# Modulated transformer block with attention, recurrent branch and routed experts

A Trainium2 kernel in Tile, and a series of changes to it. Each change is traced through the code, then its result is given.

The kernel streams weights from HBM by sync-queue DMAs into rotating tiles, forms modulation vectors from `c`, and runs the input projections as three F32R matmuls on high and low halves. The `run` driver interleaves these projection jobs with generators for attention, the recurrent branch and the modulation sums. A router then assigns tokens to 32 experts, which are processed as 16 pairs: one-hot matmuls `gather` up to `CAP` = 64 tokens per expert, `gate_up` and `down` run the feed-forward, and the result is added into `x[t]`. A conditional `overflow()` loop handles tokens beyond `CAP`, and a last layer norm writes the output. Tile derives the waits from accesses to tiles, and the slots of each pool tag bound how far loads and prefetches run ahead.

## The inputs

The reference program's inputs, by name, type and shape:

~~~text
x: float32 [1, 256, 2048]
c: float32 [1, 2048]
w_ada: float32 [1, 2048, 12288]
b_ada: float32 [1, 12288]
w_in: float32 [1, 2048, 9744]
conv_w: float32 [1, 4, 3072]
swa_sinks: float32 [1, 16]
gdn_a_log: float32 [1, 8]
gdn_dt_bias: float32 [1, 8]
gdn_norm_w: float32 [1, 128]
w_proj_a: float32 [1, 1024, 2048]
w_proj_b: float32 [1, 1024, 2048]
w_out: float32 [1, 2048, 2048]
ln1_g: float32 [1, 2048]
ln1_b: float32 [1, 2048]
w_router_group: float32 [1, 2048, 4]
b_router_group: float32 [1, 4]
w_router_expert: float32 [1, 2048, 32]
b_router_expert: float32 [1, 32]
w_gate_up: float32 [1, 32, 2048, 1024]
w_down: float32 [1, 32, 512, 2048]
ln2_g: float32 [1, 2048]
ln2_b: float32 [1, 2048]
~~~

## The kernel

This version passes the check below. Parts that the changes do not touch are left out, as marked.

~~~python
import math
from contextlib import ExitStack
import concourse.bass as bass
import concourse.tile as tile
from concourse import mybir
from concourse.bass import ds
from concourse._compat import with_exitstack
F32 = mybir.dt.float32
F32R = mybir.dt.float32r
AF = mybir.ActivationFunctionType
ALU = mybir.AluOpType
AX = mybir.AxisListType
PSUM = bass.MemoryType.PSUM
P = 128
D = 2048
KT = D // P
S = 256
NT = S // P
CH = 64
HQ = 16
GH = 8
HG = 4
NE = 32
EPG = 8
NGRP = 4
FF = 512
CAP = 64
ALPHA = 2.0 ** 0.25
LN_EPS = 1e-5
RMS_EPS = 1e-6
NW1 = 4
LATE = 6
NW2 = 7
PER = (1.5, 1.5, 1.3, 0.7)
ADA = (0.3, 1.0, 1.0, 0.8, 0.6, 0.3)
_C = {}
# ... lines 37 to 41 left out
CW = _o
_S = {}
# ... lines 44 to 48 left out
SW = _o
@with_exitstack
def tile_block(ctx: ExitStack, tc: tile.TileContext, A: dict, out: bass.AP, dbg=None, upto=99):
    nc = tc.nc
    V, SC, G, T = nc.vector, nc.scalar, nc.gpsimd, nc.tensor
    MUL, ADD, SUB = ALU.mult, ALU.add, ALU.subtract
    cp = ctx.enter_context(tc.tile_pool(name="cp", bufs=1))
    wp = ctx.enter_context(tc.tile_pool(name="wp", bufs=4))
    def wload(src):
        w = wp.tile([P, 2048], F32, tag="w", name="w")
        nc.sync.dma_start(w, src)
        return w
    def dump(name, ap):
        if dbg is not None:
            dbg(name, ap)
    cst = cp.tile([P, CW], F32, name="cst")
    sml = cp.tile([P, SW], F32, name="sml")
    rows = cp.tile([20, 512], F32, name="rows")
    nc.scalar.dma_start(sml, A["small"])
    nc.scalar.dma_start(cst, A["cst"])
    nc.scalar.dma_start(rows[0:4, :], A["b24"][4:8, :])
    nc.scalar.dma_start(rows[4:20, :], A["lnr"])
    def C(n):
        o, w = _C[n]
        return cst[:, o:o + w]
    def SM(n):
        o, w = _S[n]
        return sml[:, o:o + w]
    ident, ones = C("ident"), C("ones")
    epsl = cp.tile([P, 1], F32, name="epsl")
    epsr = cp.tile([P, 1], F32, name="epsr")
    G.memset(epsl, LN_EPS)
    G.memset(epsr, RMS_EPS)
    def ln_stats(src, nm):
        st = cp.tile([P, 4, 6], F32, tag="st", name=f"st{nm}", bufs=2)
        for j in range(4):
            V.bn_stats(st[:, j, :], src[:, j * 512:(j + 1) * 512])
        mv = cp.tile([P, 2], F32, tag="mv", name=f"mv{nm}", bufs=4)
        V.bn_aggr(mv, st)
        rs = cp.tile([P, 1], F32, tag="rs", name=f"rs{nm}", bufs=4)
        SC.activation(rs, mv[:, 1:2], AF.Sqrt, bias=epsl)
        V.reciprocal(rs, rs)
        return mv[:, 0:1], rs
    def ln_affine(dst, src, mu, rs, g, b, cols):
        V.scalar_tensor_tensor(dst[:, cols], src[:, cols], mu, g[:, cols], op0=SUB, op1=MUL)
        V.scalar_tensor_tensor(dst[:, cols], dst[:, cols], rs, b[:, cols], op0=MUL, op1=ADD)
    csil = cp.tile([P, KT], F32, name="csil")
    SC.activation(csil, SM("c"), AF.Silu)
    crep = cp.tile([P, KT, 32], F32, name="crep")
    V.tensor_copy(crep, csil.unsqueeze(2).to_broadcast([P, KT, 32]))
    sh2c = cp.tile([P, KT], F32, name="sh2c")
    sc2c = cp.tile([P, KT], F32, name="sc2c")
    R = "right"
    pre = ExitStack()
    up = ExitStack()
    ps_w = pre.enter_context(tc.tile_pool(name="ps_w", bufs=2, space=PSUM))
    ps_a = pre.enter_context(tc.tile_pool(name="ps_a", bufs=1, space=PSUM))
    ps_g = pre.enter_context(tc.tile_pool(name="ps_g", bufs=5, space=PSUM))
    r1 = pre.enter_context(tc.tile_pool(name="r1", bufs=1, side=R))
    gd = up.enter_context(tc.tile_pool(name="gd", bufs=1, side=R))
    r2 = up.enter_context(tc.tile_pool(name="r2", bufs=1, side=R))
    def pg(nm):
        return ps_g.tile([P, 512], F32, tag="g", name=nm)
    def spread(p, src, q):
        n = src.shape[0]
        T.matmul(p, ident[:n, q:q + 1].to_broadcast([n, p.shape[0]]), src, start=True, stop=True)
    def ada_first():
        pa = ps_a.tile([P, 512], F32, tag="ada", name="ada1")
        for k in range(KT):
            w = wload(A["w_ada"][k * P:(k + 1) * P, D:2 * D])
            for j in range(4):
                T.matmul(pa[32 * j:32 * j + 32, :], crep[:, k, :], w[:, 512 * j:512 * j + 512],
                         start=(k == 0), stop=False)
        for j in range(4):
            T.matmul(pa[32 * j:32 * j + 32, :], ident[:20, j:j + 1].to_broadcast([20, 32]), rows,
                     start=False, stop=True)
        mr = cp.tile([P, 512], F32, tag="mr", name="mr1")
        SC.copy(mr, pa)
        mod_cols(mr, sc1c, 1.0)
    mrs = {}
    def ada_steps(which):
        for i in which:
            acc = r1.tile([P, D], F32, tag="acc", name=f"acc{i}")
            G.memset(acc, 0.0)
            nc.scalar.dma_start(acc[0:1, :], A["b24"][4 * i:4 * i + 4, :].rearrange("(o a) b -> o (a b)", o=1))
            for k in range(KT if i < 5 else KT - LATE):
                w = wload(A["w_ada"][k * P:(k + 1) * P, i * D:(i + 1) * D])
                for hf in range(2):
                    hc = slice(hf * 1024, (hf + 1) * 1024)
                    V.scalar_tensor_tensor(acc[:, hc], w[:, hc], csil[:, k:k + 1], acc[:, hc], op0=MUL, op1=ADD)
                    yield
            pa = ps_a.tile([P, 512], F32, tag="ada", name=f"ada{i}")
            late = range(KT - LATE, KT) if i == 5 else ()
            for j in range(4):
                T.matmul(pa[32 * j:32 * j + 32, :], ones[:, :32], acc[:, 512 * j:512 * j + 512],
                         start=True, stop=not late)
            for k in late:
                yield
                w = wload(A["w_ada"][k * P:(k + 1) * P, i * D:(i + 1) * D])
                for j in range(4):
                    T.matmul(pa[32 * j:32 * j + 32, :], crep[:, k, :], w[:, 512 * j:512 * j + 512],
                             start=False, stop=(k == KT - 1))
            mr = cp.tile([P, 512], F32, tag="mr2" if i == 2 else "mr", name=f"mr{i}")
            SC.copy(mr, pa)
            mrs[i] = mr
            if i in (0, 3, 4):
                mod_cols(mr, {0: sh1c, 3: sh2c, 4: sc2c}[i], float(i == 4))
            yield
    ada = ada_steps((2, 3, 4, 5))
    def mod_cols(mr, dst, add1):
        p = pg("mc")
        for m in range(4):
            T.transpose(p[:, m * P:(m + 1) * P], mr[:, m * P:(m + 1) * P], ident)
        src = p.rearrange("p (m j r) -> p j m r", m=4, j=4)[:, :, :, 0]
        V.tensor_scalar(dst.rearrange("p (j m) -> p j m", j=4), src, 1.0, float(add1), op0=MUL, op1=ADD)
    uh = r2.tile([P, KT, S], F32R, name="uh")
    ul = r2.tile([P, KT, S], F32R, name="ul")
    sh1c = cp.tile([P, KT], F32, name="sh1c")
    sc1c = cp.tile([P, KT], F32, name="sc1c")
    xT = r1.tile([P, KT, S], F32, tag="M0", name="xT")
    for t in range(NT):
        x0 = wp.tile([P, D], F32, tag="w", name=f"x0{t}")
        nc.sync.dma_start(x0, A["x"][t * P:(t + 1) * P, :])
        mu, rs = ln_stats(x0, f"a{t}")
        V.tensor_scalar(x0, x0, mu, rs, op0=SUB, op1=MUL)
        for kq in range(4):
            p = pg(f"xt{t}{kq}")
            for k in range(4):
                T.transpose(p[:, k * P:(k + 1) * P], x0[:, (4 * kq + k) * P:(4 * kq + k + 1) * P], ident)
            SC.copy(xT[:, 4 * kq:4 * kq + 4, t * P:(t + 1) * P], p.rearrange("p (k s) -> p k s", k=4))
    def fold(add):
        for k in range(KT):
            if add:
                if k % 2:
                    SC.activation(xT[:, k, :], xT[:, k, :], AF.Identity, bias=sh1c[:, k:k + 1],
                                  scale=sc1c[:, k:k + 1])
                else:
                    V.tensor_scalar(xT[:, k, :], xT[:, k, :], sc1c[:, k:k + 1], sh1c[:, k:k + 1], op0=MUL, op1=ADD)
                SC.copy(uh[:, k, :], xT[:, k, :])
                V.tensor_tensor(ul[:, k, :], xT[:, k, :], uh[:, k, :].bitcast(F32), op=SUB)
            else:
                SC.activation(uh[:, k, :], xT[:, k, :], AF.Copy, scale=sc1c[:, k:k + 1])
                V.scalar_tensor_tensor(ul[:, k, :], xT[:, k, :], sc1c[:, k:k + 1], uh[:, k, :].bitcast(F32),
                                       op0=MUL, op1=SUB)
    ada_first()
    fold(False)
    def split(w, n=1024):
        h = r1.tile([P, n], F32R, tag="wh", name="wh", bufs=3)
        lo = r1.tile([P, n], F32R, tag="wl", name="wl", bufs=2)
        SC.copy(h, w)
        V.tensor_tensor(lo, w, h.bitcast(F32), op=SUB)
        return h, lo
    def mm3(p, a, b, first, last):
        T.matmul(p, a[0], b[0], start=first, stop=False)
        T.matmul(p, a[0], b[1], start=False, stop=False)
        T.matmul(p, a[1], b[0], start=False, stop=last)
    jobs, held = [], {}
    def pieces(todo):
        for m, use in todo:
            st = {}
            def prep(hf, m=m, st=st):
                if hf == 0:
                    st["w"] = wload(A["w_in"][m])
                return split(st["w"][:, hf * 1024:(hf + 1) * 1024])
            def fin(sp, hf, m=m, st=st, use=use):
                h, lo = sp
                if hf == 0:
                    st["p"] = ps_w.tile([P, 512], F32, tag="ws", name=f"ws{m}")
                p = st["p"]
                for k in range(8):
                    kk = slice(k * P, (k + 1) * P)
                    K = 8 * hf + k
                    mm3(p[:, :S], (h[:, kk], lo[:, kk]), (uh[:, K, :], ul[:, K, :]), K == 0, K == KT - 1)
                    if k % 2 and k < 7:
                        yield
                if hf:
                    use(p[:, :S])
            for hf in range(2):
                jobs.append((lambda hf=hf, prep=prep: prep(hf), lambda sp, hf=hf, fin=fin: fin(sp, hf)))
    def run(chain=None, per=1.0, adas=0.0, steps=None, drain=True, split_at=None):
        c = a = 0.0
        held.setdefault("n", None)
        if held["n"] is None:
            held["n"] = jobs[0][0]()
        todo = jobs[:split_at] if split_at else list(jobs)
        for i, (_, fin) in enumerate(todo):
            cur, held["n"] = held["n"], (jobs[i + 1][0]() if i + 1 < len(jobs) else None)
            sub = fin(cur)
            for _ in range(4):
                c += per / 4
                while chain is not None and c >= 1.0:
                    c -= next(chain, None) or 1.0
                a += adas / 4
                while a >= 1.0:
                    next(steps if steps is not None else ada, None)
                    a -= 1.0
                next(sub, None)
            for _ in sub:
                pass
        del jobs[:len(todo)]
        if drain and chain is not None:
            for _ in chain:
                pass
    def hilo(h, lo, src):
        SC.copy(h, src)
        V.tensor_tensor(lo, src, h.bitcast(F32), op=SUB)
    beta = gd.tile([P, NT, GH], F32, name="beta")
    cum = gd.tile([P, NT, GH], F32, name="cum")
    ecum = gd.tile([P, NT, GH], F32, name="ecum")
    kdw = gd.tile([P, NT, GH], F32, name="kdw")
    dec = gd.tile([P, 2 * NT, GH], F32, name="dec")
    def gates():
        gg = gd.tile([P, NT, GH], F32, name="gg")
        baT = gd.tile([16, S], F32, name="baT")
# ... lines 263 to 275 left out
        e1 = gd.tile([P, NT, GH], F32, name="e1")
        d1 = gd.tile([P, NT, GH], F32, name="d1")
        l1 = gd.tile([P, NT, GH], F32, name="l1")
        zz = gd.tile([P, NT, GH], F32, name="zz")
        ea = gd.tile([P, GH], F32, name="ea")
# ... lines 281 to 315 left out
    U = NT * HG
    g0s = [None, None]
    o_t = [None, None]
    def conv_todo(gi):
        g0s[gi] = r2.tile([P, 16, S], F32, tag=f"X{2 - gi}", name=f"G0{gi}")
        def use(m, ps):
            mi = 12 * gi + m
            y = g0s[gi][:, m, :]
            SC.activation(y, ps, AF.Copy, scale=conv[:, mi, 3:4])
            for sft in (1, 2, 3):
                V.scalar_tensor_tensor(y[:, sft:], ps[:, :S - sft], conv[:, mi, 3 - sft:4 - sft], y[:, sft:],
                                       op0=MUL, op1=ADD)
            if m % 4 == 3:
                SC.activation(g0s[gi][:, m - 3:m + 1, :], g0s[gi][:, m - 3:m + 1, :], AF.Silu)
        return [(20 + 12 * gi + m, lambda ps, m=m: use(m, ps)) for m in range(12)]
    def gdn(gi):
# ... lines 332 to 335 left out
        g1 = r1.tile([P, 1024 + 7 * 512], F32, tag="G1", name=f"G1{gi}")
        vt = g1[:, 0:1024].rearrange("p (t h d) -> p t h d", t=NT, h=HG)
        b5 = [g1[:, 1024 + 512 * j:1536 + 512 * j] for j in range(7)]
        def u3(ap):
            return ap.rearrange("p (u i) -> p u i", u=U)
        def ub(ap):
            return ap.unsqueeze(1).to_broadcast([P, U, 64])
        nn = gd.tile([P, 2, NT, HG], F32, tag="nn", name=f"nn{gi}")
        rn = gd.tile([P, 2, NT, HG], F32, tag="rn", name=f"rn{gi}", bufs=2)
        scr = gd.tile([P, P], F32, tag="scr", name=f"scr{gi}")
# ... lines 346 to 357 left out
        wj = gd.tile([P, NT, HG], F32, tag="wj", name=f"wj{gi}")
        wk = gd.tile([P, NT, HG], F32, tag="wk", name=f"wk{gi}")
# ... lines 360 to 370 left out
        cg = gd.tile([P, NT, HG], F32, tag="cg", name=f"cg{gi}")
# ... lines 372 to 402 left out
        lev = C("lev").rearrange("p (l i) -> p l i", l=6)
        def each(dst, L, Rr):
            for u in range(U):
                for c in range(2):
                    r = slice(64 * c, 64 * c + 64)
                    T.matmul(u3(dst)[r, u, :], u3(L)[r, u, :], Rr(u)[r, :], start=True, stop=True)
# ... lines 409 to 427 left out
        o = gd.tile([P, NT, HG, P], F32, tag="o", name=f"o{gi}", bufs=2)
# ... lines 429 to 470 left out
        ssq = gd.tile([P, NT, HG], F32, tag="ssq", name=f"ssq{gi}")
        rq = gd.tile([P, NT, HG], F32, tag="rq", name=f"rq{gi}")
# ... lines 473 to 486 left out
    def attn_todo():
        def to(i):
            return lambda ps: SC.copy(a0[:, i, :], ps)
        return [(i, to(i)) for i in range(12)]
    def attn_bias():
        shr1 = gd.tile([P, KT, 32], F32, name="shr1")
        V.tensor_copy(shr1, sh1c.unsqueeze(2).to_broadcast([P, KT, 32]))
        bc = gd.tile([P, 4], F32, name="bc")
        for q in (2, 0, 1):
# ... lines 496 to 503 left out
            bs = gd.tile([P, 512], F32, tag="bs", name=f"bs{q}")
# ... lines 505 to 519 left out
    def attn_soft(kv):
# ... lines 521 to 531 left out
        mx = r2.tile([P, NT, 4], F32, tag="mx", name=f"mx{kv}", bufs=2)
# ... lines 533 to 538 left out
        nm = r2.tile([P, NT, 4], F32, tag="nm", name=f"nm{kv}", bufs=2)
        es = r2.tile([P, NT, 4], F32, tag="es", name=f"es{kv}", bufs=2)
# ... lines 541 to 549 left out
        sm_ = r2.tile([P, NT, 4], F32, tag="sm", name=f"sm{kv}", bufs=2)
# ... lines 551 to 567 left out
    def attn_out(g):
        for h in range(4):
            po = pg(f"po{g}{h}")
            for half in range(2):
# ... lines 572 to 575 left out
                PT = r2.tile([P, 384], F32, tag="PT", name=f"PT{kv}{h}", bufs=2)
# ... lines 577 to 583 left out
    def attn():
        at["P"] = r1.tile([P, 3, 1536], F32, tag="G1", name="attP")
        oo = r1.tile([P, 2, 8, S], F32R, tag="M0", name="oA")
        oh[0], ol[0] = oo[:, 0], oo[:, 1]
        for g in range(2):
            yield from attn_soft(2 * g)
            yield from attn_soft(2 * g + 1)
            yield from attn_out(g)
    def seq(*gens):
        for x in gens:
            yield from x
    a0 = r2.tile([P, KT, S], F32, tag="X1", name="a0")
# ... lines 596 to 605 left out
    szT = gd.tile([P, 8, S], F32, name="szT")
    def tz(j):
        def f(ps):
            SC.copy(szT[:, j, :], ps)
            if j == 7:
                SC.activation(szT, szT, AF.Silu)
        return f
# ... lines 613 to 617 left out
    mga = r2.tile([P, KT, S], F32, tag="X2", name="mga")
    mh = ml = None
    def proj_todo(ab, use):
        late = []
        for m in range(KT):
            st = {}
            def sig(ps, m=m, st=st):
                st["g"] = gd.tile([P, S], F32, tag="gt", name=f"gt{ab}_{m}", bufs=3)
                SC.activation(st["g"], ps, AF.Sigmoid)
            def prep(m=m):
                if m % 2 == 0:
                    wpj[0] = wload(A["w_pab"][8 * ab + m // 2])
                return split(wpj[0][:, (m % 2) * 1024:(m % 2 + 1) * 1024])
            def fin(sp, m=m, st=st):
                h, lo = sp
                p = ps_w.tile([P, 512], F32, tag="ws", name=f"pp{ab}{m}")
                for k in range(8):
                    kk = slice(k * P, (k + 1) * P)
                    mm3(p[:, :S], (h[:, kk], lo[:, kk]), (oh[ab][:, k, :], ol[ab][:, k, :]), k == 0, k == 7)
                    if k % 2 and k < 7:
                        yield
                use(m, p[:, :S], st["g"])
# ... lines 640 to 644 left out
    def use_a(m, p, gt):
        V.tensor_tensor(mga[:, m, :], p, gt, op=MUL)
    def use_b(m, p, gt):
        V.tensor_tensor(gt, p, gt, op=MUL)
        V.tensor_tensor(gt, mga[:, m, :], gt, op=ADD)
        hilo(mh[:, m, :], ml[:, m, :], gt)
    proj_todo(0, use_a)
    run(gdn(1), PER[3], ADA[3])
    def out_b():
        oo = r2.tile([P, 2, 8, S], F32R, tag="X1", name="oB")
        oh[1], ol[1] = oo[:, 0], oo[:, 1]
        for j in range(8):
            p = pg(f"ot{j}")
            for t in range(NT):
                T.transpose(p[:, t * P:(t + 1) * P], o_t[j // HG][:, t, j % HG, :], ident)
            V.scalar_tensor_tensor(szT[:, j, :], p[:, :S], SM("nw"), szT[:, j, :], op0=MUL, op1=MUL)
            hilo(oh[1][:, j, :], ol[1][:, j, :], szT[:, j, :])
            yield
    mh = r1.tile([P, KT, S], F32R, tag="M0", name="mh")
    ml = r1.tile([P, KT, S], F32R, tag="G1", name="ml")
# ... lines 665 to 667 left out
    mo = ctx.enter_context(tc.tile_pool(name="mo", bufs=1, reuse_waits="tile"))
    x = [mo.tile([P, D], F32, name=f"x{t}") for t in range(NT)]
    for t in range(NT):
        nc.sync.dma_start(x[t], A["x"][t * P:(t + 1) * P, :])
    wm1 = ctx.enter_context(tc.tile_pool(name="wm1", bufs=NW1, reuse_waits="tile"))
    rwx = ExitStack()
    rw = rwx.enter_context(tc.tile_pool(name="rw", bufs=1, side=R, reuse_waits="tile"))
    ahead = []
    def load_ahead():
        n = len(ahead)
        w = wm1.tile([P, 2048], F32, tag="w1", name="w1")
        nc.sync.dma_start(w, A["w_gu"][(n % 2) * 8 + n // 2])
        ahead.append(w)
# ... lines 681 to 685 left out
                def prep(hf, c=c, q=q, st=st):
                    if hf == 0:
                        st["w"] = wload(A["w_out"][4 * c + q])
                        if q == 3 and c in (0, 1):
                            load_ahead()
                    return split(st["w"][:, hf * 1024:(hf + 1) * 1024])
# ... lines 692 to 707 left out
    sb = mo.tile([P, NT, 4, 6], F32, name="sb")
    sx = mo.tile([P, NT, 4, 6], F32, name="sx")
    g2b = mo.tile([P, D], F32, name="g2b")
    xh = [mo.tile([P, D], F32, name=f"xh{t}") for t in range(NT)]
    L = mo.tile([P, NT, 36], F32, name="L")
    br = rw.tile([P, 36], F32, name="br")
    ncs = rw.tile([P, 36], F32, name="ncs")
    ws = rw.tile([P, KT, 36], F32, name="ws")
    gc = [rw.tile([P, 512], F32, tag="gc", name=f"gc{c}", bufs=2) for c in range(4)]
    l1 = []
    def g1_row(c):
        p = ps_w.tile([P, 512], F32, tag="ws", name=f"g1{c}")
        spread(p, mrs[2], 32 * c)
        SC.copy(gc[c], p)
    def router_prep():
        wr = SM("wr").rearrange("p (k c) -> p k c", k=KT)
        mod2 = rw.tile([P, KT, 2], F32, name="mod2")
# ... lines 725 to 727 left out
        pb = ps_w.tile([P, 512], F32, tag="ws", name="pbr")
        for k in range(KT):
            T.matmul(pb[:36, 0:2], wr[:, k, :], mod2[:, k, :], start=(k == 0), stop=(k == KT - 1))
        rc = rw.tile([36, 2], F32, name="rcol")
        V.tensor_copy(rc, pb[:36, 0:2])
        pb = ps_w.tile([P, 512], F32, tag="ws", name="pbr2")
# ... lines 734 to 738 left out
    def g2_rows():
        for c in range(4):
            p = ps_w.tile([P, 512], F32, tag="ws", name=f"g2{c}")
            spread(p, mrs[5], 32 * c)
            SC.copy(g2b[:, c * 512:(c + 1) * 512], p)
    def evac(c, ps):
        cs = slice(c * 512, (c + 1) * 512)
        for t in range(NT):
            mt = rw.tile([P, 512], F32, tag="mt", name=f"mt{c}{t}", bufs=2)
# ... lines 748 to 752 left out
        if c == 0:
            for q in (0, 4):
                w = wm1.tile([P, D], F32, tag="w1", name=f"l1{q}")
# ... lines 756 to 764 left out
    def both(sv, nm):
        mv = mo.tile([P, NT, 2], F32, name=f"mv{nm}")
        for t in range(NT):
            V.bn_aggr(mv[:, t, :], sv[:, t])
        rs = mo.tile([P, NT, 1], F32, name=f"rs{nm}")
        SC.activation(rs, mv[:, :, 1:2], AF.Sqrt, bias=epsl)
        V.reciprocal(rs, rs)
        return mv, rs
    mv, rs = both(sb, "b")
    pl = ps_w.tile([P, 512], F32, tag="ws", name="pl")
    for c in range(4):
        cs = slice(c * 512, (c + 1) * 512)
        uq = rw.tile([P, 4, S], F32, tag="uq", name=f"uq{c}", bufs=2)
        for t in range(NT):
# ... lines 779 to 782 left out
            for k in range(4):
                T.transpose(p[:, k * P:(k + 1) * P], x[t][:, (4 * c + k) * P:(4 * c + k + 1) * P], ident)
            SC.copy(uq[:, :, t * P:(t + 1) * P], p.rearrange("p (k s) -> p k s", k=4))
        for _ in range(2):
            next(ada, None)
        for k in range(4):
            K = 4 * c + k
            T.matmul(pl[:36, :S], ws[:, K, :], uq[:, k, :], start=(K == 0), stop=(K == KT - 1))
    lt = rw.tile([36, S], F32, name="lt")
    SC.copy(lt, pl[:36, :S])
    pl = ps_w.tile([P, 512], F32, tag="ws", name="plt")
    for t in range(NT):
# ... lines 795 to 801 left out
    nmr = mo.tile([P, NT, 1], F32, name="nmr")
# ... lines 803 to 811 left out
    ps_gu = ctx.enter_context(tc.tile_pool(name="ps_gu", bufs=2, space=PSUM, reuse_waits="tile"))
    ps_d = ctx.enter_context(tc.tile_pool(name="ps_d", bufs=2, space=PSUM, reuse_waits="tile"))
    ps_m = ctx.enter_context(tc.tile_pool(name="ps_m", bufs=2, space=PSUM, reuse_waits="tile"))
    def pm(nm):
        return ps_m.tile([P, 512], F32, tag="m", name=nm)
    mo = ctx.enter_context(tc.tile_pool(name="moe", bufs=1, reuse_waits="tile"))
    def sm_tile(n, nm):
        return mo.tile([P, NT, n], F32, name=nm)
    def b3(ap, n):
        return ap.to_broadcast([P, NT, n])
    def tied_max(src, n, dn, nm):
        mxv = sm_tile(1, f"mv_{nm}")
        V.tensor_reduce(mxv[:, :, 0], src, axis=AX.X, op=ALU.max)
        q = sm_tile(n, f"q_{nm}")
        V.tensor_tensor(q, src, b3(mxv, n), op=ALU.is_equal)
        V.tensor_tensor(q, q, C(dn).unsqueeze(1).to_broadcast([P, NT, n]), op=MUL)
        qm = sm_tile(1, f"qm_{nm}")
        V.tensor_reduce(qm[:, :, 0], q, axis=AX.X, op=ALU.max)
        V.tensor_tensor(q, q, b3(qm, n), op=ALU.is_equal)
        return mxv, q
    def b4(og_):
        return og_.unsqueeze(3).to_broadcast([P, NT, NGRP, 8])
    def by_group(ap):
        return ap.rearrange("p t (g e) -> p t g e", g=NGRP)
    gl = L[:, :, 0:4]
    mg, og = tied_max(gl, 4, "d4", "g")
    tg = sm_tile(NE, "tg")
    for t in range(NT):
        V.tensor_tensor(tg[:, t, :].rearrange("p (g e) -> p g e", g=NGRP),
# ... lines 841 to 849 left out
    V.tensor_add(msk8, o1, o2)
    msk = sm_tile(NE, "msk")
    comb = sm_tile(NE, "comb")
    def over_groups(dst, src):
        for t in range(NT):
            V.tensor_tensor(dst[:, t, :].rearrange("p (g e) -> p g e", g=NGRP),
                            src[:, t, :].unsqueeze(1).to_broadcast([P, NGRP, 8]),
                            og[:, t, :].unsqueeze(2).to_broadcast([P, NGRP, 8]), op=MUL)
    over_groups(msk, msk8)
    pos = sm_tile(NE, "pos")
    for t in range(NT):
        p = pm(f"rk{t}")
        T.matmul(p[:, :NE], C("lt"), msk[:, t, :], start=True, stop=(t == 0))
        if t:
            T.matmul(p[:, :NE], ones, msk[:, 0, :], start=False, stop=True)
        V.scalar_tensor_tensor(pos[:, t, :], msk[:, t, :], -4096.0, p[:, :NE], op0=MUL, op1=ADD)
    eg = sm_tile(4, "eg")
    sg = sm_tile(1, "sg")
# ... lines 868 to 872 left out
    def weights():
        V.tensor_reduce(sg[:, :, 0], eg, axis=AX.X, op=ADD)
        V.scalar_tensor_tensor(sg, e2, 1.0, sg, op0=ADD, op1=MUL)
        V.reciprocal(sg, sg)
        V.tensor_tensor(e2, e2, sg, op=MUL)
        V.tensor_tensor(o1, o1, b3(sg, 8), op=MUL)
        V.tensor_tensor(o2, o2, b3(e2, 8), op=MUL)
        V.tensor_add(o1, o1, o2)
        over_groups(comb, o1)
    cnt = mo.tile([P, NE], F32, name="cnt")
    cmax = mo.tile([P, 1], mybir.dt.int32, name="cmax")
    cmaxf = mo.tile([P, 1], F32, name="cmaxf")
    def counts():
        p = pm("cnt")
        for t in range(NT):
            T.matmul(p[:, :NE], ones, msk[:, t, :], start=(t == 0), stop=(t == NT - 1))
        V.tensor_copy(cnt, p[:, :NE])
        V.tensor_reduce(cmaxf, cnt, axis=AX.X, op=ALU.max)
        V.tensor_copy(cmax, cmaxf)
    def slots(pr, pos2):
        Gs = []
        for t in range(NT):
            Gt = mo.tile([P, 2, CAP], F32, tag=f"G{t}", name=f"G{pr}_{t}")
            V.tensor_tensor(Gt, pos2[:, t, :].unsqueeze(2).to_broadcast([P, 2, CAP]),
                            C("iom").unsqueeze(1).to_broadcast([P, 2, CAP]), op=ALU.is_equal)
            Gs.append(Gt)
        return Gs
    def back(pr, Gs, comb2):
        GT = mo.tile([P, NT, P], F32, tag="GT", name=f"GT{pr}", bufs=2)
        p = pm(f"gt{pr}")
        for t in range(NT):
            Gw = mo.tile([P, 2, CAP], F32, tag=f"Gw{t}", name=f"Gw{pr}_{t}")
            V.tensor_tensor(Gw, Gs[t], comb2[:, t, :].unsqueeze(2).to_broadcast([P, 2, CAP]), op=MUL)
            T.transpose(p[:, t * P:(t + 1) * P], Gw.rearrange("p e s -> p (e s)"), ident)
        V.tensor_copy(GT, p[:, :S].rearrange("p (t s) -> p t s", t=NT))
        return GT
    def gather(pr, Gs):
        XT = mo.tile([P, KT, P], F32, tag="XT", name=f"XT{pr}")
        for kq in range(4):
            p = pm(f"xg{pr}_{kq}")
            for k in range(4):
                for t in range(NT):
                    T.matmul(p[:, k * P:(k + 1) * P], xh[t][:, (4 * kq + k) * P:(4 * kq + k + 1) * P],
                             Gs[t].rearrange("p e s -> p (e s)"), start=(t == 0), stop=(t == NT - 1))
            for k in range(4):
                K = 4 * kq + k
                SC.activation(XT[:, K, :], p[:, k * P:(k + 1) * P], AF.Identity, bias=sh2c[:, K:K + 1],
                              scale=sc2c[:, K:K + 1])
        return XT
    def gate_up(pr, XT, load):
        pgt = ps_gu.tile([P, 512], F32, tag="g", name=f"pg{pr}")
        pup = ps_gu.tile([P, 512], F32, tag="u", name=f"pu{pr}")
        for kk in range(8):
            we = [load(e, kk) for e in range(2)]
            for k2 in range(2):
                k = 2 * kk + k2
                for hv, dst in ((0, pgt), (1, pup)):
                    for e in range(2):
                        T.matmul(dst[64 * e:64 * e + 64, :], XT[:, k, 64 * e:64 * e + 64],
                                 we[e][:, k2 * 1024 + hv * 512:k2 * 1024 + hv * 512 + 512],
                                 start=(k == 0), stop=(k == KT - 1))
        hs = mo.tile([P, FF], F32, tag="hs", name=f"hs{pr}")
        SC.activation(hs, pgt, AF.Silu)
        V.tensor_tensor(hs, hs, pup, op=MUL)
        return hs
    def down(pr, hs, GT, load):
        p = pm(f"ht{pr}")
        for f in range(4):
            T.transpose(p[:, f * P:(f + 1) * P], hs[:, f * P:(f + 1) * P], ident)
        hT = mo.tile([P, 4, P], F32, tag="hT", name=f"hT{pr}")
        V.tensor_copy(hT, p.rearrange("p (f s) -> p f s", f=4))
        for c in range(4):
            cs = slice(c * 512, (c + 1) * 512)
            we = [load(e, c) for e in range(2)]
            pd = ps_d.tile([P, 512], F32, tag="d", name=f"pd{pr}_{c}")
            for f in range(4):
                for e in range(2):
                    T.matmul(pd[64 * e:64 * e + 64, :], hT[:, f, 64 * e:64 * e + 64],
                             we[e][:, f * 512:(f + 1) * 512], start=(f == 0), stop=(f == 3))
            dn = mo.tile([P, 512], F32, tag="dn", name=f"dn{pr}_{c}", bufs=2)
            V.tensor_tensor(dn, pd, g2b[:, cs], op=MUL)
            for t in range(NT):
                p = pm(f"cb{pr}_{c}{t}")
                T.matmul(p, GT[:, t, :], dn, start=True, stop=True)
                V.tensor_tensor(x[t][:, cs], x[t][:, cs], p, op=ADD)
    wm = ctx.enter_context(tc.tile_pool(name="wm", bufs=NW2, side=R, reuse_waits="tile"))
    nld = [0]
    rings = [1] * 2 + [None] * NW2 + [wload] * 4 + [1] * 2
    def wload2(src):
        j = nld[0] % len(rings)
        nld[0] += 1
        if rings[j] is wload:
            return wload(src)
        if rings[j]:
            w = wm1.tile([P, 2048], F32, tag="w1", name="w1")
        else:
            w = wm.tile([P, 2048], F32, tag="w2", name="w2")
        nc.sync.dma_start(w, src)
        return w
    def gu_load(pr, e, kk):
        if pr == 0 and 2 * kk + e < len(ahead):
            return ahead[2 * kk + e]
        return wload2(A["w_gu"][(2 * pr + e) * 8 + kk])
    def pair(pr):
        return pos[:, :, 2 * pr:2 * pr + 2], comb[:, :, 2 * pr:2 * pr + 2]
    def overflow():
        NU = 3 * (NE // 2)
        ov = mo
        rp = ov.tile([P, NT, 3 * NE], F32, name="ov_pos")
        rc = ov.tile([P, NT, 3 * NE], F32, name="ov_comb")
        need = ov.tile([P, NU], F32, name="ov_need")
        pc = ov.tile([P, NE // 2], F32, name="ov_pc")
        V.tensor_reduce(pc, cnt.rearrange("p (a b) -> p a b", b=2), axis=AX.X, op=ALU.max)
        for r in range(3):
            V.tensor_scalar(rp[:, :, NE * r:NE * (r + 1)], pos, float(CAP * (r + 1)), None, op0=ALU.subtract)
            V.tensor_copy(rc[:, :, NE * r:NE * (r + 1)], comb)
            V.tensor_scalar(need[:, 16 * r:16 * r + 16], pc, float(CAP * (r + 1)), None, op0=ALU.is_gt)
        pf = [ov.tile([P, NU], F32, name=f"ov_pf{j}") for j in range(2)]
        V.tensor_copy(pf[0], need)
        for j in range(6):
            d = 1 << j
            a, b = pf[j % 2], pf[(j + 1) % 2]
            V.tensor_copy(b[:, :d], a[:, :d])
            V.tensor_tensor(b[:, d:], a[:, d:], a[:, :NU - d], op=ALU.add)
        incl, eq = pf[0], pf[1]
        nn = ov.tile([P, 1], mybir.dt.int32, name="ov_n")
        V.tensor_copy(nn, incl[:, NU - 1:NU])
        V.tensor_tensor(incl, incl, need, op=ALU.subtract)
        pid = C("pid")
        V.tensor_scalar(eq, incl, pid, None, op0=ALU.is_equal)
        V.tensor_tensor(eq, eq, need, op=ALU.mult)
        V.tensor_tensor(eq, eq, C("iota")[:, :NU], op=ALU.mult)
        col = ov.tile([P, 32], F32, name="ov_col")
        V.tensor_reduce(col[:, 0:1], eq, axis=AX.X, op=ALU.add)
        V.tensor_copy(col[:, 1:32], col[:, 0:1].to_broadcast([P, 31]))
        p = pm("ov_row")
        T.matmul(p[:32, :P], col, ident, start=True, stop=True)
        lu = ov.tile([32, P], F32, name="ov_lu")
        lp = ov.tile([32, P], F32, name="ov_lp")
        lui = ov.tile([32, P], mybir.dt.int32, name="ov_lui")
        lpi = ov.tile([32, P], mybir.dt.int32, name="ov_lpi")
        V.tensor_copy(lu, p[:32, :P])
        V.tensor_scalar(lp, lu, 16.0, -16.0, op0=ALU.is_ge, op1=ALU.mult)
        V.tensor_add(lp, lp, lu)
        V.tensor_scalar(lu, lp, 16.0, -16.0, op0=ALU.is_ge, op1=ALU.mult)
        V.tensor_add(lp, lp, lu)
        V.tensor_copy(lui, p[:32, :P])
        V.tensor_copy(lpi, lp)
        n = nc.values_load(nn[0:1, 0:1], min_val=0, max_val=NU)
        with tc.For_i(0, n, 1) as i:
            u = nc.values_load(lui[0:1, ds(i, 1)], engines=[mybir.EngineType.DVE], min_val=0, max_val=NU - 1)
            q = nc.values_load(lpi[0:1, ds(i, 1)], engines=[mybir.EngineType.SP], min_val=0, max_val=NE // 2 - 1)
            p2_ = ov.tile([P, NT, 2], F32, name="ov_p2")
            c2_ = ov.tile([P, NT, 2], F32, name="ov_c2")
            V.tensor_copy(p2_, rp[:, :, ds(u * 2, 2)])
            V.tensor_copy(c2_, rc[:, :, ds(u * 2, 2)])
            Gs = slots("ov", p2_)
            XT = gather("ov", Gs)
            GT = back("ov", Gs, c2_)
            hs = gate_up("ov", XT, lambda e, kk: wload2(
                A["w_gu"][ds(q * 16 + (e * 8 + kk), 1)].rearrange("o p f -> (o p) f")))
            down("ov", hs, GT, lambda e, f: wload2(
                A["w_dn"][ds(q * 8 + (e * 4 + f), 1)].rearrange("o p f -> (o p) f")))
    NP = NE // 2
    OVP = 8
    nxt = None
    for pr in range(NP):
        if pr == OVP:
            mxc = nc.values_load(cmax[0:1, 0:1], min_val=0, max_val=S)
            with tc.If(mxc > CAP):
                overflow()
        if nxt is None:
            Gs = slots(pr, pair(pr)[0])
            XT = gather(pr, Gs)
            if pr == 0:
                weights()
                counts()
                for t in range(NT):
                    SC.activation(x[t], x[t], AF.Copy, scale=ALPHA)
            GT = back(pr, Gs, pair(pr)[1])
        else:
            XT, GT = nxt
        hs = gate_up(pr, XT, lambda e, kk: gu_load(pr, e, kk))
        nxt = None
        if pr + 1 not in (OVP, NP):
            Gs = slots(pr + 1, pair(pr + 1)[0])
            XT1 = gather(pr + 1, Gs)
            nxt = (XT1, back(pr + 1, Gs, pair(pr + 1)[1]))
        down(pr, hs, GT, lambda e, f: wload2(A["w_dn"][(2 * pr + e) * 4 + f]))
    l2g, l2b = [wp.tile([P, D], F32, tag="w", name=f"l2{n}") for n in "gb"]
    for dst, q in ((l2g, 12), (l2b, 16)):
        for c in range(4):
            p = pm(f"l2{q + c}")
            spread(p, rows, q + c)
            SC.copy(dst[:, c * 512:(c + 1) * 512], p)
    st = [ln_stats(x[t], f"d{t}") for t in range(NT)]
    nb = cp.tile([P, 1], F32, name="nb")
    V.tensor_tensor(nb, st[1][0], st[1][1], op=MUL)
    V.tensor_scalar(nb, nb, -1.0, None, op0=MUL)
    for t, hf in ((1, 0), (0, 0), (0, 1), (1, 1)):
        hc = slice(hf * 1024, (hf + 1) * 1024)
        if (t, hf) == (1, 0):
            SC.activation(x[t][:, hc], x[t][:, hc], AF.Identity, bias=nb, scale=st[t][1])
            G.tensor_tensor(x[t][:, hc], x[t][:, hc], l2g[:, hc], op=MUL)
            G.tensor_tensor(x[t][:, hc], x[t][:, hc], l2b[:, hc], op=ADD)
        else:
            ln_affine(x[t], x[t], *st[t], l2g, l2b, hc)
        nc.sync.dma_start(out[t * P:(t + 1) * P, hc], x[t][:, hc])
def _consts():
    import numpy as np
    a = np.zeros((P, CW), np.float32)
    def put(n, v):
        o, w = _C[n]
        a[:v.shape[0], o:o + w] = v
# ... lines 1087 to 1104 left out
    put("lev", np.concatenate(lev, 1))
    put("iota", np.broadcast_to(np.arange(CAP)[None, :], (P, CAP)))
    put("iom", np.broadcast_to(np.arange(CAP)[None, :] - 4096.0, (P, CAP)))
    put("d4", np.broadcast_to(4.0 - np.arange(4)[None, :], (P, 4)))
    put("d8", np.broadcast_to(8.0 - np.arange(8)[None, :], (P, 8)))
    put("pid", j)
    return a
def pack(inp):
# ... lines 1113 to 1115 left out
    r["x"] = g["x"].reshape(S, D)
    r["w_ada"] = g["w_ada"].reshape(D, 6 * D)
    r["b24"] = g["b_ada"].reshape(24, 512)
    order = []
# ... lines 1120 to 1134 left out
    def put(n, v):
        o, wd = _S[n]
        sm[:, o:o + wd] = v
# ... lines 1138 to 1155 left out
    r["lnr"] = np.concatenate([g[n].reshape(4, 512) for n in ("ln1_g", "ln1_b", "ln2_g", "ln2_b")], 0)
    r["w_gu"] = g["w_gate_up"].reshape(NE, 8, 2, P, 2 * FF).transpose(0, 1, 3, 2, 4).reshape(NE * 8, P, D)
    r["w_dn"] = g["w_down"].reshape(NE, 4, P, 4, 512).transpose(0, 3, 2, 1, 4).reshape(NE * 4, P, D)
    return {k: np.ascontiguousarray(v) for k, v in r.items()}
def kernel(**inputs):
# ... lines 1161 to 1163 left out
    from concourse.bass_utils import run_bass_kernel_spmd as _run
    nc = _bacc.Bacc("TRN2", target_bir_lowering=False, num_devices=1)
    arrays = pack(inputs)
    aps = {k: nc.dram_tensor(f"in_{k}", v.shape, _mybir.dt.from_np(v.dtype), kind="ExternalInput").ap()
           for k, v in arrays.items()}
    o = nc.dram_tensor("out_0", (S, D), F32, kind="ExternalOutput").ap()
    with _tile.TileContext(nc) as tc:
        tile_block(tc, aps, o)
    r = _run(nc, [{f"in_{k}": v for k, v in arrays.items()}], core_ids=[0])
    return r.results[0]["out_0"].reshape(1, S, D)
~~~

## The check

Each version is built for the chip and then run in the instruction-level simulator with its race detector on. The run must end, and the outputs must be finite and agree with the reference within bounds. A version can fail by a data race (a PSUM bank conflict among them), a semaphore race, a deadlock, NaN or inf, wrong values, a read of memory that it has not written, or a refusal by the build. The simulator fills memory that was never written with NaN and refuses most reads of bytes that still belong to an earlier tile. Tile gives a tile its slot at its first write; tiles of one tag take their slots in the order in which the code first writes them, while other ready work may be reordered; a deadlock over slots is found when the kernel is built.

## Change 1, to the kernel above

This one passes the check and is taken as given; some later changes start from it.

~~~diff
--- before.py
+++ after.py
@@ -958,6 +958,10 @@
     wm = ctx.enter_context(tc.tile_pool(name="wm", bufs=NW2, side=R, reuse_waits="tile"))
     nld = [0]
     rings = [1] * 2 + [None] * NW2 + [wload] * 4 + [1] * 2
+    def wload_m(src):
+        w = wm.tile([P, 2048], F32, tag="w2", name="w2")
+        nc.sync.dma_start(w, src)
+        return w
     def wload2(src):
         j = nld[0] % len(rings)
         nld[0] += 1
~~~

## Change 2, on top of change 1

~~~diff
--- before.py
+++ after.py
@@ -1037,14 +1037,17 @@
                 A["w_gu"][ds(q * 16 + (e * 8 + kk), 1)].rearrange("o p f -> (o p) f")))
             down("ov", hs, GT, lambda e, f: wload2(
                 A["w_dn"][ds(q * 8 + (e * 4 + f), 1)].rearrange("o p f -> (o p) f")))
+    def last_rows():
+        l2 = [wp.tile([P, D], F32, tag="w", name=f"l2{n}") for n in "gb"]
+        for dst, q in zip(l2, (12, 16)):
+            for c in range(4):
+                p = pm(f"l2{q + c}")
+                spread(p, rows, q + c)
+                SC.copy(dst[:, c * 512:(c + 1) * 512], p)
+        return l2
     NP = NE // 2
-    OVP = 8
     nxt = None
     for pr in range(NP):
-        if pr == OVP:
-            mxc = nc.values_load(cmax[0:1, 0:1], min_val=0, max_val=S)
-            with tc.If(mxc > CAP):
-                overflow()
         if nxt is None:
             Gs = slots(pr, pair(pr)[0])
             XT = gather(pr, Gs)
@@ -1058,17 +1061,16 @@
             XT, GT = nxt
         hs = gate_up(pr, XT, lambda e, kk: gu_load(pr, e, kk))
         nxt = None
-        if pr + 1 not in (OVP, NP):
+        if pr + 1 < NP:
             Gs = slots(pr + 1, pair(pr + 1)[0])
             XT1 = gather(pr + 1, Gs)
             nxt = (XT1, back(pr + 1, Gs, pair(pr + 1)[1]))
+        if pr == NP - 1:
+            l2g, l2b = last_rows()
         down(pr, hs, GT, lambda e, f: wload2(A["w_dn"][(2 * pr + e) * 4 + f]))
-    l2g, l2b = [wp.tile([P, D], F32, tag="w", name=f"l2{n}") for n in "gb"]
-    for dst, q in ((l2g, 12), (l2b, 16)):
-        for c in range(4):
-            p = pm(f"l2{q + c}")
-            spread(p, rows, q + c)
-            SC.copy(dst[:, c * 512:(c + 1) * 512], p)
+    mxc = nc.values_load(cmax[0:1, 0:1], min_val=0, max_val=S)
+    with tc.If(mxc > CAP):
+        overflow()
     st = [ln_stats(x[t], f"d{t}") for t in range(NT)]
     nb = cp.tile([P, 1], F32, name="nb")
     V.tensor_tensor(nb, st[1][0], st[1][1], op=MUL)
~~~

The change moves the `overflow()` block after the last pair, prefetches at every pair boundary, and fills `l2g` and `l2b` before the last `down`. Two things are to be checked: whether each later `wload` tile of `wp` tag `"w"` can get a slot while `l2g` and `l2b` are held, and whether `x[t]` holds every pair's and `overflow()`'s contribution before `ln_stats`.

`wp` has `bufs=4`, and `last_rows` writes `l2g` and `l2b` under tag `"w"`, the tag that `wload` uses. Their last reads are in the closing loop, by `ln_affine` and `G.tensor_tensor`, so two slots remain until then. The last `down` can live with two: each chunk `c` loads two tiles, and its own eight matmuls read and release them.

`overflow()` loads through `wload2`. One trip makes 16 loads in `gate_up` and 8 in `down`; these 24 steps round the 15 entries of `rings` pass all four `wload` entries. Four or more tiles under a tag of four slots use all four. The conditional is scheduled as one unit, so it needs four free slots to start, and two are free.

`x[t]` closes the circle. The block's `down` adds into `x[t]`, `ln_stats` reads it after the block, and `ln_affine` needs those statistics. The block waits for `l2g` and `l2b`, their release waits for `ln_affine`, and `ln_affine` waits for the block.

Verdict: it deadlocks.

Result: the version deadlocked.

~~~text
DeadlockException: Deadlock detected!
Tile w_13504 (needed by I-13322, BassTileConditionalBlock from kernel.py::1072) is waiting for a slot of tag 'w' (without tag= or offset=, a tile's tag is its name) of pool 'wp' (bufs=4); only 2 of that tag's slots are held (by l2b_13192, l2g_13191), but this control-flow block can't start until as many are free as its body uses.
If the tiles on a line above must be live at the same time, raise bufs= for their tag or give some of them another tag.
  line 1176, in kernel: with _tile.TileContext(nc) as tc:
~~~

## Change 3, to the kernel above

~~~diff
--- before.py
+++ after.py
@@ -1054,7 +1054,7 @@
             XT, GT = nxt
         hs = gate_up(pr, XT, lambda e, kk: gu_load(pr, e, kk))
         nxt = None
-        if pr + 1 not in (OVP, NP):
+        if pr + 1 < NP:
             Gs = slots(pr + 1, pair(pr + 1)[0])
             XT1 = gather(pr + 1, Gs)
             nxt = (XT1, back(pr + 1, Gs, pair(pr + 1)[1]))
~~~

The change lets the last pair before `OVP` also prepare the next pair's `XT` and `GT`, ahead of the conditional `overflow()` block. Two things are to be checked: whether `GT`, with `bufs=2`, has a slot for `back` inside the loop, and whether `XT`, a single slot, is free for `overflow()`'s `gather` while the next pair's `gate_up` is still to read its own.

`GT` has `bufs=2`. At `pr` 7, `back` fills one slot for pair 8 while pair 7's `GT` occupies the other. Pair 7's `down` is traced before the block and is the last reader of its tile, so one slot returns for `back("ov", Gs, c2_)`, whose tile is read in the same trip. `GT` has the slot it needs.

`XT` names no `bufs`, so it has the single slot of `moe`. At `pr` 7 the test `pr + 1 < NP` is 8 < 16, and `gather` fills that slot for pair 8. Its readers are the 64 matmuls of pair 8's `gate_up`, traced after `overflow()`. The block's `gather("ov", Gs)` needs one slot of tag `"XT"`, and none is free.

The readers cannot pass the block. They write `pgt` and `pup`, tags `"g"` and `"u"`, which are first written in code order: the block's tiles, then pair 8's. The block waits for pair 8's `XT`, that release waits for pair 8's `gate_up`, and that `gate_up` waits for the block: a deadlock.

Verdict: it deadlocks.

Result: the version deadlocked.

~~~text
DeadlockException: Deadlock detected!
Tile XTov_11404 (needed by I-11298, BassTileConditionalBlock from kernel.py::1042) is waiting for a slot of tag 'XT' of pool 'moe' (bufs=1); all of that tag's slots are held by XT8_11131.
If the tiles on a line above must be live at the same time, raise bufs= for their tag or give some of them another tag.
  line 1170, in kernel: with _tile.TileContext(nc) as tc:
~~~

## Change 4, on top of change 1

~~~diff
--- before.py
+++ after.py
@@ -889,6 +889,7 @@
         V.tensor_copy(cnt, p[:, :NE])
         V.tensor_reduce(cmaxf, cnt, axis=AX.X, op=ALU.max)
         V.tensor_copy(cmax, cmaxf)
+    warm = mo.tile([P, 1], F32, name="warm")
     def slots(pr, pos2):
         Gs = []
         for t in range(NT):
@@ -933,6 +934,8 @@
                                  start=(k == 0), stop=(k == KT - 1))
         hs = mo.tile([P, FF], F32, tag="hs", name=f"hs{pr}")
         SC.activation(hs, pgt, AF.Silu)
+        if pr == NE // 2 - 1:
+            SC.activation(warm, epsl, AF.Sqrt)
         V.tensor_tensor(hs, hs, pup, op=MUL)
         return hs
     def down(pr, hs, GT, load):
@@ -970,7 +973,7 @@
         if rings[j]:
             w = wm1.tile([P, 2048], F32, tag="w1", name="w1")
         else:
-            w = wm.tile([P, 2048], F32, tag="w2", name="w2")
+            return wload_m(src)
         nc.sync.dma_start(w, src)
         return w
     def gu_load(pr, e, kk):
@@ -1033,18 +1036,21 @@
             Gs = slots("ov", p2_)
             XT = gather("ov", Gs)
             GT = back("ov", Gs, c2_)
-            hs = gate_up("ov", XT, lambda e, kk: wload2(
+            hs = gate_up("ov", XT, lambda e, kk: wload_m(
                 A["w_gu"][ds(q * 16 + (e * 8 + kk), 1)].rearrange("o p f -> (o p) f")))
-            down("ov", hs, GT, lambda e, f: wload2(
+            down("ov", hs, GT, lambda e, f: wload_m(
                 A["w_dn"][ds(q * 8 + (e * 4 + f), 1)].rearrange("o p f -> (o p) f")))
+    def last_rows():
+        l2 = [wp.tile([P, D], F32, tag="w", name=f"l2{n}") for n in "gb"]
+        for dst, q in zip(l2, (12, 16)):
+            for c in range(4):
+                p = pm(f"l2{q + c}")
+                spread(p, rows, q + c)
+                SC.copy(dst[:, c * 512:(c + 1) * 512], p)
+        return l2
     NP = NE // 2
-    OVP = 8
     nxt = None
     for pr in range(NP):
-        if pr == OVP:
-            mxc = nc.values_load(cmax[0:1, 0:1], min_val=0, max_val=S)
-            with tc.If(mxc > CAP):
-                overflow()
         if nxt is None:
             Gs = slots(pr, pair(pr)[0])
             XT = gather(pr, Gs)
@@ -1058,17 +1064,16 @@
             XT, GT = nxt
         hs = gate_up(pr, XT, lambda e, kk: gu_load(pr, e, kk))
         nxt = None
-        if pr + 1 not in (OVP, NP):
+        if pr + 1 < NP:
             Gs = slots(pr + 1, pair(pr + 1)[0])
             XT1 = gather(pr + 1, Gs)
             nxt = (XT1, back(pr + 1, Gs, pair(pr + 1)[1]))
+        if pr == NP - 1:
+            l2g, l2b = last_rows()
         down(pr, hs, GT, lambda e, f: wload2(A["w_dn"][(2 * pr + e) * 4 + f]))
-    l2g, l2b = [wp.tile([P, D], F32, tag="w", name=f"l2{n}") for n in "gb"]
-    for dst, q in ((l2g, 12), (l2b, 16)):
-        for c in range(4):
-            p = pm(f"l2{q + c}")
-            spread(p, rows, q + c)
-            SC.copy(dst[:, c * 512:(c + 1) * 512], p)
+    mxc = nc.values_load(cmax[0:1, 0:1], min_val=0, max_val=S)
+    with tc.If(mxc > CAP):
+        overflow()
     st = [ln_stats(x[t], f"d{t}") for t in range(NT)]
     nb = cp.tile([P, 1], F32, name="nb")
     V.tensor_tensor(nb, st[1][0], st[1][1], op=MUL)
~~~

The change moves `overflow()` after all pairs with its loads through `wload_m`, fills `l2g` and `l2b` before the last `down`, prefetches at every boundary, and adds a `Sqrt` into `warm`. Two things are to be checked: whether every `wp` load traced after `last_rows` finds a slot beside `l2g` and `l2b`, and whether `overflow()` finds its `wm`, `XT` and `GT` slots free of tiles with later readers.

`l2g` and `l2b` hold two of the four slots of tag `"w"` until the closing `ln_affine`. After `last_rows` the last `down` makes eight `wload2` calls, and `rings` has four `wload` entries in 15, so at most four calls ask `wp`. A chunk `c` loads two tiles; its eight matmuls read only `hT` and those two and need no later load, so the next chunk's loads can wait for the slots that they release. Two slots suffice. `overflow()` loads its weights through `wload_m` alone and asks `wp` for nothing.

At `pr` 15 the test `pr + 1 < NP` is false, so the `XT` slot last serves pair 15, whose `gate_up` is traced before the block. Pair 15's `GT` is last read by its `down`, also before. Every earlier `"w2"` tile is read by a `gate_up` or `down` ahead of the block, so all seven slots of `wm` come free. Inside, 24 loads per trip arrive two per chunk and leave with that chunk's matmuls.

`x[t]` receives all 16 pairs, then the block's sums, before `ln_stats` reads it. `warm` gains no reader.

Verdict: it passes the check.

Result: the version passed the check.

## Change 5, on top of change 4

~~~diff
--- before.py
+++ after.py
@@ -889,7 +889,6 @@
         V.tensor_copy(cnt, p[:, :NE])
         V.tensor_reduce(cmaxf, cnt, axis=AX.X, op=ALU.max)
         V.tensor_copy(cmax, cmaxf)
-    warm = mo.tile([P, 1], F32, name="warm")
     def slots(pr, pos2):
         Gs = []
         for t in range(NT):
@@ -934,8 +933,6 @@
                                  start=(k == 0), stop=(k == KT - 1))
         hs = mo.tile([P, FF], F32, tag="hs", name=f"hs{pr}")
         SC.activation(hs, pgt, AF.Silu)
-        if pr == NE // 2 - 1:
-            SC.activation(warm, epsl, AF.Sqrt)
         V.tensor_tensor(hs, hs, pup, op=MUL)
         return hs
     def down(pr, hs, GT, load):
@@ -961,10 +958,6 @@
     wm = ctx.enter_context(tc.tile_pool(name="wm", bufs=NW2, side=R, reuse_waits="tile"))
     nld = [0]
     rings = [1] * 2 + [None] * NW2 + [wload] * 4 + [1] * 2
-    def wload_m(src):
-        w = wm.tile([P, 2048], F32, tag="w2", name="w2")
-        nc.sync.dma_start(w, src)
-        return w
     def wload2(src):
         j = nld[0] % len(rings)
         nld[0] += 1
@@ -973,7 +966,7 @@
         if rings[j]:
             w = wm1.tile([P, 2048], F32, tag="w1", name="w1")
         else:
-            return wload_m(src)
+            w = wm.tile([P, 2048], F32, tag="w2", name="w2")
         nc.sync.dma_start(w, src)
         return w
     def gu_load(pr, e, kk):
@@ -1036,9 +1029,9 @@
             Gs = slots("ov", p2_)
             XT = gather("ov", Gs)
             GT = back("ov", Gs, c2_)
-            hs = gate_up("ov", XT, lambda e, kk: wload_m(
+            hs = gate_up("ov", XT, lambda e, kk: wload2(
                 A["w_gu"][ds(q * 16 + (e * 8 + kk), 1)].rearrange("o p f -> (o p) f")))
-            down("ov", hs, GT, lambda e, f: wload_m(
+            down("ov", hs, GT, lambda e, f: wload2(
                 A["w_dn"][ds(q * 8 + (e * 4 + f), 1)].rearrange("o p f -> (o p) f")))
     def last_rows():
         l2 = [wp.tile([P, D], F32, tag="w", name=f"l2{n}") for n in "gb"]
~~~

The change removes `warm` and `wload_m`, and sends the weight loads of `overflow()` through the rotating `wload2` again. Two things are to be checked: whether the `rings` positions reached inside `overflow()` only ask for `wp` slots that can be freed while `l2g` and `l2b` await the final `ln_affine`, and whether the `wm1` and `wm` tiles used there can be released within the loop body.

`rings` has 2 + 7 + 4 + 2 = 15 entries, and entries 9 to 12 are `wload`. One trip of the loop in `overflow()` calls `wload2` 16 times in `gate_up` and 8 times in `down`. Wherever `nld[0]` stands, 24 consecutive steps cover every entry, so the body writes at least four tiles of tag `"w"` in `wp`, which has `bufs=4`. The conditional is one unit to the scheduler and needs those four slots at its start. `last_rows` is traced before it, and `l2g` and `l2b` hold two; two are free.

Those two cannot come back. `ln_affine` reads `l2g` and `l2b` together with statistics of `x[t]`, and `ln_stats` is traced after the block whose `down` adds into `x[t]`. The block waits for the two tiles, the tiles for `ln_affine`, `ln_affine` for `ln_stats`, and `ln_stats` for the block. The build meets a deadlock.

The `wm1` and `wm` tiles are not part of this circle: the body's own matmuls read them, and each is released within its trip.

Verdict: it deadlocks.

Result: the version deadlocked.

~~~text
DeadlockException: Deadlock detected!
Tile w_13504 (needed by I-13322, BassTileConditionalBlock from kernel.py::1068) is waiting for a slot of tag 'w' (without tag= or offset=, a tile's tag is its name) of pool 'wp' (bufs=4); only 2 of that tag's slots are held (by l2b_13192, l2g_13191), but this control-flow block can't start until as many are free as its body uses.
If the tiles on a line above must be live at the same time, raise bufs= for their tag or give some of them another tag.
  line 1172, in kernel: with _tile.TileContext(nc) as tc:
~~~
